# Two-layer decoder: mLSTM layer, differential attention layer, MLPs, adaptive norms

A Trainium2 kernel in Tile, and a series of changes to it. Each change is traced through the code, then its result is given.

The kernel runs an mLSTM layer of four heads over eight chunks of tokens and then a differential-attention layer of eight heads, each followed by an MLP. The large projections split both operands into two `F32R` parts and issue three matmuls per step into PSUM, which ScalarE and VectorE evacuate. The attention loop steps through `seq`, 64 pairs of head and query block, and issues `scores`, `combine` and `values` for different pairs in one iteration, and `subnorm` once a head's half is complete. Between them it resumes two generators: `chunks`, which stores the remaining V projection in `vdr`, and `project_a`, which projects token half 0 of the result; `done`, `goal` and `ready` pace the first, `begun` and `back` the second. Reads and writes of one buffer are ordered as the code writes them, and each tag's `bufs` limits how many of its tiles are live.

## The inputs

The reference program's inputs, by name, type and shape:

~~~text
x: float32 [1, 1024, 1024]
c: float32 [1, 1024]
positions: int32 [1, 1024]
ada_w: float32 [2, 1024, 6144]
ada_b: float32 [2, 6144]
norm_mix_g: float32 [2, 1024]
norm_mlp_g: float32 [2, 1024]
mlp_w_up: float32 [2, 1024, 4096]
mlp_w_down: float32 [2, 4096, 1024]
mlstm_w_in: float32 [1, 1024, 3080]
mlstm_b_gates: float32 [1, 2, 4]
mlstm_head_g: float32 [1, 1024]
mlstm_w_out: float32 [1, 1024, 1024]
kv_norm_g: float32 [1024]
kv_ada_w: float32 [1024, 2048]
kv_ada_b: float32 [2048]
kv_w: float32 [1024, 2048]
diff_w_q: float32 [1, 1024, 1024]
diff_lambda: float32 [1, 4, 64]
diff_subln_g: float32 [1, 128]
diff_w_out: float32 [1, 1024, 1024]
final_norm_g: float32 [1024]
~~~

## The kernel

This version passes the check below. Parts that the changes do not touch are left out, as marked.

~~~python
import math
from contextlib import ExitStack, nullcontext
import concourse.bass as bass
import concourse.tile as tile
from concourse import mybir
from concourse._compat import with_exitstack
F32 = mybir.dt.float32
F32R = mybir.dt.float32r
I32 = mybir.dt.int32
AF = mybir.ActivationFunctionType
ALU = mybir.AluOpType
AX = mybir.AxisListType
PSUM = bass.MemoryType.PSUM
DRAM = bass.MemoryType.DRAM
P = 128
T = 1024
D = 1024
NB = D // P
HT = 512
AH, DK, DV = 4, 128, 256
VW = DV + 2
NC = T // P
BH, BD, BV = 8, 64, 128
FFG = (6, 6, 5, 5, 5, 5)
AHEAD = 2
LAG = 1
OTB = 2
STEPS = "scnv"
FULL, PSTEP = 5, 2
ORDER = {(0, 8): (0, 1, 2, 3, 4, 5, 6, 7), (0, 4): (0, 1, 2, 3), (4, 8): (4, 5, 6, 7)}
WPRI = 300
LN_EXP = "natural_log_exp_and_others"
NG = 2 * AH
EPS = 1e-6
SUB_EPS = 1e-5
LAM_INIT = 0.8 - 0.6 * math.exp(-0.3 * (2 - 1))
BIG = 1e30
V_ADAB, V_KVB, V_NMIX, V_NMLP, V_KVN, V_FIN, V_HEAD, V_SUB, V_FREQ = 0, 96, 112, 128, 144, 152, 160, 168, 169
NVEC = 170
C_ID, C_ONE, C_NEG, C_TRI, C_LO, C_HI, C_LAST, C_CAUS = range(8)
CK = 3
@with_exitstack
def tile_yoco(ctx: ExitStack, tc: tile.TileContext, x, c, pos, cst, vec, bg, lp, ada,
              w_in, w_v0, w_v, w_o, w_mo, w_kv, w_vb, w_q, w_do, w_up, w_dn, out, stop=None):
    nc = tc.nc
    pe, act, dve, sp = nc.tensor, nc.scalar, nc.vector, nc.sync
    cp = ctx.enter_context(tc.tile_pool(name="cp", bufs=1))
    rawp = ctx.enter_context(tc.tile_pool(name="rawp", bufs=3))
    wp = ctx.enter_context(tc.tile_pool(name="wp", bufs=3))
    dr = ctx.enter_context(tc.tile_pool(name="dr", bufs=1, space=DRAM))
    pools = {}
    def gps():
        return pools["g"].tile([P, HT], F32, tag="g", name="gps")
    def nps():
        return pools["n"].tile([P, HT], F32, tag="n", name="nps")
    def ctile(shape, name, dt=F32):
        return cp.tile(shape, dt, tag=name, name=name)
    def f32(ap):
        return ap.bitcast(F32)
    silp = ExitStack()
    sil = silp.enter_context(tc.tile_pool(name="silp", bufs=1, side="right")).tile([P, D], F32, tag="sil", name="sil")
# ... lines 62 to 75 left out
    tdr = dr.tile([2, 8, T], F32, tag="tdr", name="tdr")
    xdr = dr.tile([P, 2, NB, HT], F32, tag="xdr", name="xdr")
    kdr = dr.tile([2, 2 * BH, BD, T], F32, tag="kdr", name="kdr")
    qdr = dr.tile([2 * BH, 2, BD, T], F32, tag="qdr", name="qdr")
    odr = dr.tile([2, BH, 2, P, HT], F32, tag="odr", name="odr")
    vdr = dr.tile([BH, P, NC, BV], F32, tag="vdr", name="vdr")
    def silu(dst, src, tmp):
        act.activation(tmp, src, AF.Sigmoid)
        dve.tensor_tensor(out=dst, in0=src, in1=tmp, op=ALU.mult)
    stmp = rawp.tile([P, D], F32, tag="raw", name="stmp")
    silu(sil, sil, stmp)
    with ExitStack() as ph:
        rp = ph.enter_context(tc.tile_pool(name="rp", bufs=1))
        w = T // 16
        pi = rp.tile([P, w], I32, tag="pi", name="pi")
        sp.dma_start(out=pi, in_=pos.rearrange("(c t) -> c t", t=w).partition_broadcast(8))
        ang = rp.tile([P, w], F32, tag="ang", name="ang")
        cos = rp.tile([P, w], F32, tag="cos", name="cos")
        sin = rp.tile([P, w], F32, tag="sin", name="sin")
        dve.tensor_copy(out=ang, in_=pi)
        dve.tensor_scalar(out=ang, in0=ang, scalar1=vc[:, V_FREQ:V_FREQ + 1], scalar2=None, op0=ALU.mult)
        MAGIC = 12582912.0
# ... lines 98 to 115 left out
    def ada_bias(n):
        dve.tensor_tensor(out=mod[:, n - 7:n + 1], in0=mod[:, n - 7:n + 1],
                          in1=vc[:, V_ADAB + n - 7:V_ADAB + n + 1], op=ALU.add)
    def ada_tile(n):
        r = rawp.tile([P, D], F32, tag="raw", name="adar")
        sp.dma_start(out=r, in_=ada[n])
        dve.tensor_tensor_reduce(r, r, sil, 1.0, 0.0, ALU.mult, ALU.add, mod[:, n:n + 1])
    pend = [n for n in range(16, 48)] + [n for n in range(96, 112)] + [n for n in range(48, 96)]
    def bgwork(k=1):
        for _ in range(k):
            if pend:
                n = pend.pop(0)
                ada_tile(n)
                if n % 8 == 7:
                    ada_bias(n)
    def mcol(l, which, nb):
        return mod[:, l * 48 + which * 8 + nb:l * 48 + which * 8 + nb + 1]
    def scale_cols(slot, sc0, g0):
        dve.scalar_tensor_tensor(acol[:, slot, :], mod[:, sc0:sc0 + 8], 1.0, vc[:, g0:g0 + 8], ALU.add, ALU.mult)
    def split(ph, pl, src):
        act.copy(out=ph, in_=src)
        dve.tensor_tensor(out=pl, in0=src, in1=f32(ph), op=ALU.subtract)
    def wload(src, shape, nbg=1):
        with tc.high_priority(offset=WPRI):
            r = rawp.tile(shape, F32, tag="raw", name="wraw")
            sp.dma_start(out=r, in_=src)
            h = wp.tile(shape, F32R, tag="wh", name="wh")
            l = wp.tile(shape, F32R, tag="wl", name="wl")
            split(h, l, r)
        bgwork(nbg)
        return h, l
    def mm3(ps, wh, wl, a, b, first, last):
        pe.matmul(ps, lhsT=wh, rhs=a, start=first, stop=False)
        pe.matmul(ps, lhsT=wh, rhs=b, start=False, stop=False)
        pe.matmul(ps, lhsT=wl, rhs=a, start=False, stop=last)
    def gemm(srcs, nk, ah, al, consume, nbg=1, halves=(0, 1), first=2, merged=False, hooks=None, pre=None,
             after=None, joint=False):
        sizes = [first]
        while sum(sizes) < len(srcs):
            sizes.append(min(2, len(srcs) - sum(sizes)))
        groups = [list(range(sum(sizes[:i]), sum(sizes[:i + 1]))) for i in range(len(sizes))]
        def load(g):
            return [wload(srcs[i], [P, nk, P], nbg(i) if callable(nbg) else nbg) for i in g]
        nxt = pre or load(groups[0])
        for gi, g in enumerate(groups):
            ws, n = nxt, len(g)
            if hooks and gi in hooks:
                hooks[gi]()
            if merged and gi == 0:
                passes = [[(h, i) for h in halves for i in range(n)]]
            else:
                passes = [[(halves[0], i) for i in range(n)]]
                if len(halves) == 1 and gi:
                    passes = [[(halves[0], i)] for i in range(n)]
                elif len(halves) == 2:
                    if gi == 0:
                        passes += [[(halves[1], i) for i in range(min(2, n))]] + [[(halves[1], i)] for i in range(2, n)]
                    else:
                        passes += [[(halves[1], i)] for i in range(n)]
            held = {}
            for pi, cells in enumerate(passes):
                for c in cells:
                    held[c] = gps()
                for k in range(nk):
                    for h, i in cells:
                        mm3(held[h, i], ws[i][0][:, k], ws[i][1][:, k], ah(h, k), al(h, k), k == 0, k == nk - 1)
                    if k == 0 and pi == 0 and gi + 1 < len(groups):
                        nxt = load(groups[gi + 1])
                for h in halves:
                    if joint and gi == 0 and (h, 0) in held and (h, 1) not in held:
                        continue
                    idx = sorted(i for hh, i in held if hh == h)
                    if idx:
                        consume(g[idx[0]], h, [held.pop((h, i)) for i in idx])
                        if after and idx[-1] == n - 1 and (gi, h) in after:
                            after[gi, h]()
    def yhk(half, k):
        return yh[:, half, k]
    def ylk(half, k):
        return yl[:, half, k]
    def token_steps(src, w, consume, nbg=1, hook=None, gate=nullcontext):
        ws = [wload(src[j], [P, 4, w], nbg) for j in range(2)]
        for tb in range(NC):
            ps = gps()[:, :w]
# ... lines 200 to 204 left out
                    pe.matmul(ps, lhsT=a, rhs=wh[:, k % 4], start=k == 0, stop=False)
                    pe.matmul(ps, lhsT=a, rhs=wl[:, k % 4], start=False, stop=False)
                    pe.matmul(ps, lhsT=b, rhs=wh[:, k % 4], start=False, stop=k == NB - 1)
            consume(tb, ps)
            yield
            if tb == 3 and hook:
                hook()
    def token_major(*args, **kw):
        for _ in token_steps(*args, **kw):
            pass
    def sumsq(np_, src, half, first):
        if first:
            act.activation(acc[half], src, AF.Square)
        else:
            s = np_.tile([P, HT], F32, tag="s", name="sq")
            act.activation(s, src, AF.Square)
            dve.tensor_tensor(out=acc[half], in0=acc[half], in1=s, op=ALU.add)
    def rstd_of(np_, half, ps=None):
# ... lines 223 to 225 left out
        v = np_.tile([P, HT], F32, tag="s", name="nv")
        q = np_.tile([P, HT], F32, tag="s", name="nq")
        r = np_.tile([P, HT], F32, tag=f"rb{half}", name="rb", bufs=1)
# ... lines 229 to 235 left out
    def modulate1(np_, xt, rb, half, k, a, b, on_act=False):
        z = np_.tile([P, HT], F32, tag="s", name="z")
        dve.tensor_tensor(out=z, in0=xt[:, half, k], in1=rb, op=ALU.mult)
        act.activation(yh[:, half, k], z, AF.Identity, bias=b, scale=a)
        if on_act:
            act.activation(z, z, AF.Identity, bias=b, scale=a)
        else:
            dve.tensor_scalar(out=z, in0=z, scalar1=a, scalar2=b, op0=ALU.mult, op1=ALU.add)
        dve.tensor_tensor(out=yl[:, half, k], in0=z, in1=f32(yh[:, half, k]), op=ALU.subtract)
    def modulate(np_, xt, rb, half, slot, shift):
        for k in range(NB):
            modulate1(np_, xt, rb, half, k, acol[:, slot, k:k + 1], shift(k), k % 2 == 1)
    def rstd_small(lp2, d1, n):
        r = lp2.tile([P, n], F32, tag="r", name="r")
        w2 = lp2.tile([P, n], F32, tag="w2", name="w2")
        act.activation(r, d1, AF.Ln)
        act.activation(r, r, AF.Exp, scale=-0.5)
        dve.tensor_tensor(out=w2, in0=r, in1=r, op=ALU.mult)
        dve.scalar_tensor_tensor(w2, w2, -0.5, d1, ALU.mult, ALU.mult)
        dve.scalar_tensor_tensor(r, w2, 1.5, r, ALU.add, ALU.mult)
        return r
    def load_x(xt, src):
        for half in range(2):
            for k in range(0, NB, 4):
                sp.dma_start(out=xt[:, half, k:k + 4], in_=src[:, half, k:k + 4])
    def finish(xt):
        for half in range(2):
            sp.dma_start(out=out[:, half], in_=xt[:, half])
    start = ExitStack()
    xp = start.enter_context(tc.tile_pool(name="xp", bufs=1, side="right"))
    np_ = start.enter_context(tc.tile_pool(name="np0", bufs=4, side="right"))
    pools["g"] = start.enter_context(tc.tile_pool(name="pg0", bufs=4, space=PSUM))
    pools["n"] = start.enter_context(tc.tile_pool(name="pn0", bufs=2, space=PSUM))
    xt = xp.tile([P, 2, NB, HT], F32, tag="x", name="x")
    with ExitStack() as ph:
        ap0 = ph.enter_context(tc.tile_pool(name="ap0", bufs=8))
        def ada_pair(k):
            for n in (k, 8 + k):
                r = ap0.tile([P, D], F32, tag="r", name="adar")
                sp.dma_start(out=r, in_=ada[n])
                dve.tensor_tensor_reduce(r, r, sil, 1.0, 0.0, ALU.mult, ALU.add, mod[:, n:n + 1])
            dve.tensor_tensor(out=mod[:, k:k + 9:8], in0=mod[:, k:k + 9:8],
                              in1=vc[:, V_ADAB + k:V_ADAB + k + 9:8], op=ALU.add)
            dve.scalar_tensor_tensor(acol[:, 0, k:k + 1], mod[:, 8 + k:9 + k], 1.0, vc[:, V_NMIX + k:V_NMIX + k + 1],
                                     ALU.add, ALU.mult)
        def norm0(half):
            ps = nps()
            for k in range(NB):
                q = np_.tile([P, HT], F32, tag="s", name="sq")
                act.activation(q, xt[:, half, k], AF.Square)
                pe.matmul(ps, lhsT=one, rhs=q, start=k == 0, stop=k == NB - 1)
            return rstd_of(np_, half, ps)
# ... lines 288 to 304 left out
    mp = mps.enter_context(tc.tile_pool(name="mp", bufs=1))
    qT = mp.tile([P, AH, T], F32, tag="qT", name="qT")
    kT = mp.tile([P, AH, T], F32, tag="kT", name="kT")
    gt = mp.tile([P, NC, NG], F32, tag="gt", name="gt")
    bgt = mp.tile([P, NG], F32, tag="bgt", name="bgt")
    sp.dma_start(out=bgt, in_=bg.partition_broadcast(P))
    cm = mp.tile([P, 8 - CK, P], F32, tag="cm", name="cm")
    sp.dma_start(out=cm, in_=cst[:, CK:])
    with start:
        def qk_out(g, half, pss):
            for i, ps in enumerate(pss):
                nb = g + i
                if nb < AH:
                    act.copy(out=qT[:, nb, half * HT:half * HT + HT], in_=ps)
                else:
                    act.mul(out=kT[:, nb - AH, half * HT:half * HT + HT], in_=ps, mul=float(DK ** -0.5))
# ... lines 321 to 323 left out
    vp = vps.enter_context(tc.tile_pool(name="vp", bufs=1, side="right"))
    va = vp.tile([P, NC, AH, VW], F32, tag="va", name="va")
    dve.memset(va[:, :, :, DV:], 1.0)
    def transposed(half, psum):
        for vb in range(NB):
            ps = psum(vb)
            h, v0 = vb // 2, (vb % 2) * P
            for q in range(4):
                pe.transpose(ps[:, q * P:(q + 1) * P], va[:, half * 4 + q, h, v0:v0 + P], ident)
            g = vc[:, V_HEAD + vb:V_HEAD + vb + 1]
            act.mul(out=yh[:, half, vb], in_=ps, mul=g)
            dve.scalar_tensor_tensor(yl[:, half, vb], ps, g, f32(yh[:, half, vb]), ALU.mult, ALU.subtract)
    with ExitStack() as ph:
        pools["g"] = ph.enter_context(tc.tile_pool(name="pg1", bufs=3, space=PSUM))
        pm = ph.enter_context(tc.tile_pool(name="pm", bufs=1, space=PSUM))
        def v_out(h):
            off = NG if h == 0 else 0
            def f(tb, ps):
                act.copy(out=va[:, tb, h, 0:DV], in_=ps[:, off:])
                if h == 0:
                    dve.tensor_tensor(out=gt[:, tb], in0=ps[:, 0:NG], in1=bgt, op=ALU.add)
            return f
        token_major(w_v0, DV + NG, v_out(0))
        def small(name):
            return mp.tile([P, NC, AH], F32, tag=name, name=name)
# ... lines 349 to 363 left out
        def flat(t):
            return t.rearrange("p c h -> p (c h)")
        with ExitStack() as ph1:
            trp = ph1.enter_context(tc.tile_pool(name="tr", bufs=1))
            rows = trp.tile([AH, 3, T], F32, tag="rows", name="rows")
            for j, src in enumerate((ic, lf)):
                for half in range(2):
                    ps = pm.tile([P, HT], F32, tag="mb", name="rps")
# ... lines 372 to 375 left out
            ps = pm.tile([P, HT], F32, tag="mb", name="mps")
            for q in range(NC):
                pe.transpose(ps[:, q * AH:(q + 1) * AH], rows[:, 2, q * P:(q + 1) * P], cs[0:AH, C_ID, 0:AH])
            dve.tensor_copy(out=flat(m), in_=ps[:, 0:NC * AH])
        lp2 = ph.enter_context(tc.tile_pool(name="lp2", bufs=2))
        ps = pm.tile([P, HT], F32, tag="mb", name="mps")
# ... lines 382 to 387 left out
        dve.tensor_copy(out=b0[:, 0], in_=nb0[:, 0])
        dve.tensor_tensor(out=b0[:, 1:], in0=nb0[:, 1:], in1=ml[:, 0:NC - 1], op=ALU.add)
        dve.tensor_tensor(out=me, in0=ml, in1=fe, op=ALU.subtract)
        dve.tensor_tensor(out=wsx, in0=u, in1=me, op=ALU.subtract)
# ... lines 392 to 395 left out
        def recurrence(h):
            C = None
            for half in range(2):
                chs = slice(half * 4, half * 4 + 4)
                tsl = [slice((half * 4 + q) * P, (half * 4 + q + 1) * P) for q in range(4)]
                q0 = 1 if half == 0 else 0
                mb = pm.tile([P, 4, P], F32, tag="mb", name="mb")
                for q in range(4):
                    pe.transpose(mb[:, q], mm[:, half * 4 + q, h:h + 1].to_broadcast([P, P]), ident)
                wi = lp2.tile([P, 4, P], F32, tag="wi", name="wi")
                dve.tensor_tensor(out=wi, in0=mb, in1=cm[:, C_CAUS - CK:C_CAUS - CK + 1].to_broadcast([P, 4, P]), op=ALU.add)
                qs = lp2.tile([P, 4, P], F32, tag="qs", name="qs")
# ... lines 408 to 414 left out
                sps = pm.tile([P, 4, P], F32, tag="s", name="sps")
# ... lines 416 to 418 left out
                kps = pm.tile([P, 4, P], F32, tag="k", name="kps")
                for q in range(4):
                    pe.transpose(kps[:, q], kT[:, h, tsl[q]], ident)
                kw = lp2.tile([P, 4, P], F32, tag="kw", name="kw")
                dve.tensor_tensor(out=kw, in0=kps, in1=wsx[:, chs, h].unsqueeze(2).to_broadcast([P, 4, P]), op=ALU.mult)
                ss = lp2.tile([P, 4], F32, tag="ss", name="ss")
                for q in range(4):
                    ch = half * 4 + q
                    ps = pm.tile([P, HT], F32, tag="h", name="hps")[:, :VW]
# ... lines 428 to 430 left out
                    if ch < NC - 1:
                        Cn = lp2.tile([P, VW], F32, tag="C", name="C")
                        st = pm.tile([P, HT], F32, tag="st", name="stps")[:, :VW]
                        pe.matmul(st, lhsT=kw[:, q], rhs=va[:, ch, h], start=True, stop=True)
                        if ch == 0:
                            dve.tensor_copy(out=Cn, in_=st)
                        else:
                            dve.scalar_tensor_tensor(Cn, C, wold[:, ch, h:h + 1], st, ALU.mult, ALU.add)
                        C = Cn
                    act.copy(out=va[:, ch, h], in_=ps)
                    jk = lp2.tile([P, DV], F32, tag="jk", name="jk", bufs=1)
                    act.activation(jk, va[:, ch, h, 0:DV], AF.Square, accum_out=ss[:, q:q + 1])
                den = va[:, chs, h, DV]
                d1 = lp2.tile([P, 4], F32, tag="d1", name="d1")
                dve.scalar_tensor_tensor(d1, den, -1.0, den, ALU.mult, ALU.max)
                dve.tensor_tensor(out=d1, in0=d1, in1=em[:, chs, h], op=ALU.max)
                dve.tensor_scalar(out=d1, in0=d1, scalar1=1e18, scalar2=None, op0=ALU.min)
                dve.scalar_tensor_tensor(d1, d1, EPS, d1, ALU.mult, ALU.mult)
                dve.scalar_tensor_tensor(d1, ss, 1.0 / DV, d1, ALU.mult, ALU.add)
                dve.tensor_scalar(out=d1, in0=d1, scalar1=1e-37, scalar2=None, op0=ALU.max)
                r = rstd_small(lp2, d1, 4)
                dve.tensor_tensor(out=va[:, chs, h, 0:DV], in0=va[:, chs, h, 0:DV],
                                  in1=r.unsqueeze(2).to_broadcast([P, 4, DV]), op=ALU.mult)
        def o_out(h):
            def f(tb, ps):
                s = lp2.tile([P, DV], F32, tag="os", name="os")
                sig[0] = act.activation(s, ps, AF.Sigmoid)
                dve.tensor_tensor(out=va[:, tb, h, 0:DV], in0=va[:, tb, h, 0:DV], in1=s, op=ALU.mult)
            return f
        sig = [None]
        for h in range(AH):
            recurrence(h)
            if h + 1 < AH:
                token_major(w_v[h], DV, v_out(h + 1))
        for h in range(AH):
            token_major(w_o[h], DV, o_out(h),
                        hook=(lambda: transposed(0, lambda vb: pm.tile([P, HT], F32, tag="mb" if vb % 2 else "s", name="tps")))
                        if h == AH - 1 else None)
        with tc.issue_after(sig[0].ins):
            act.preload_act_table_set(LN_EXP)
    mps.close()
    def residual(np_, xt, gcol, norm):
        def f(g, half, pss):
            for i, ps in enumerate(pss):
                nb = g + i
                dve.scalar_tensor_tensor(xt[:, half, nb], ps, gcol(nb), xt[:, half, nb], ALU.mult, ALU.add)
                if norm:
                    sumsq(np_, xt[:, half, nb], half, nb == 0)
        return f
    def mlp_norm(np_, l, xt, slot, half=0):
        def f():
            rb = rstd_of(np_, half)
            modulate(np_, xt, rb, half, slot, lambda k: mcol(l, 3, k))
        return f
    def mlp(np_, l, xt, slot, nbg, hook, before=None):
        mlp_norm(np_, l, xt, slot, 1)()
        with ExitStack() as ph:
            hp = ph.enter_context(tc.tile_pool(name=f"hp{l}", bufs=1))
            hh = hp.tile([P, 2, max(FFG), HT], F32R, tag="hh", name="hh")
            hl = hp.tile([P, 2, max(FFG), HT], F32R, tag="hl", name="hl")
            f0, d0 = 0, 0
            for gi, n in enumerate(FFG):
                def up_out(g, half, pss):
                    for i, ps in enumerate(pss):
                        j = g + i
                        r = np_.tile([P, HT], F32, tag="s", name="r")
                        act.activation(r, ps, AF.Relu)
                        act.activation(hh[:, half, j], r, AF.Square)
                        dve.tensor_tensor(out=r, in0=r, in1=r, op=ALU.mult)
                        dve.tensor_tensor(out=hl[:, half, j], in0=r, in1=f32(hh[:, half, j]), op=ALU.subtract)
                gemm([w_up[l, f0 + j] for j in range(n)], NB, yhk, ylk, up_out, nbg if gi else lambda i: nbg * (0, 0, 0, 3, 3, 2)[i],
                     first=2 if gi else 3)
                if gi == len(FFG) - 1 and before:
                    before()
                srcs = []
                for nb in range(NB):
                    srcs.append(w_dn[l, d0:d0 + P * P * n].rearrange("(p k c) -> p k c", p=P, k=n))
                    d0 += P * P * n
                last = gi == len(FFG) - 1
                res = residual(np_, xt, lambda nb: mcol(l, 5, nb), last)
                for halves in (((0,), (1,)) if last else ((0, 1),)):
                    gemm(srcs, n, lambda half, k: hh[:, half, k], lambda half, k: hl[:, half, k], res,
                         0 if last else nbg, halves, hooks={1: hook} if hook and halves == (1,) else None)
                f0 += n
    def resident(ph, name):
        xp = ph.enter_context(tc.tile_pool(name="xp" + name, bufs=1))
        np_ = ph.enter_context(tc.tile_pool(name="np" + name, bufs=4))
        pools["g"] = ph.enter_context(tc.tile_pool(name="pg" + name, bufs=4, space=PSUM))
        pools["n"] = ph.enter_context(tc.tile_pool(name="pn" + name, bufs=3, space=PSUM))
        return xp.tile([P, 2, NB, HT], F32, tag="x", name="x"), np_
    l0 = ExitStack()
    xt, np_ = resident(l0, "1")
    def project0(half, hooks):
        gemm([w_mo[n] for n in range(8)], NB, yhk, ylk, residual(np_, xt, lambda nb: mcol(0, 2, nb), True), 0, (half,),
             hooks=hooks)
    load_x(xt, x)
    project0(0, {1: lambda: transposed(1, lambda vb: nps())})
    if stop != 1:
        scale_cols(1, 32, V_NMLP)
        norm1 = mlp_norm(np_, 0, xt, 1)
    project0(1, {1: norm1} if stop != 1 else None)
    vps.close()
    if stop == 1:
# ... lines 534 to 538 left out
    def q_norm(half):
        def f():
            kvn[half] = rstd_of(np_, half)
            modulate(np_, xt, kvn[half], half, 3, lambda k: mcol(1, 0, k))
            sp.dma_start(out=xdr[:, half], in_=xt[:, half])
        return f
    if stop != 2:
        l0hook = q_norm(0)
    mlp(np_, 0, xt, 1, 1, l0hook if stop != 2 else None, lambda: scale_cols(3, 48 + 8, V_NMIX + 8))
    if stop == 2:
        finish(xt)
# ... lines 550 to 554 left out
    scr = rps.enter_context(tc.tile_pool(name="scr", bufs=2, side="right"))
    cos = scr.tile([P, T], F32, tag="cos", name="cos", bufs=1)
    sin = scr.tile([P, T], F32, tag="sin", name="sin", bufs=1)
    for j, t in enumerate((cos, sin)):
        sp.dma_start(out=t, in_=tdr[j].partition_broadcast(16))
    def rope_out(dst, scale):
        def f(g, half, pss):
            tsl = slice(half * HT, half * HT + HT)
            def store(nb, src, sc):
                h = scr.tile([P, HT], F32R, tag="sh", name="sh")
                l = scr.tile([P, HT], F32R, tag="sl", name="sl")
                if sc != 1.0:
                    act.mul(out=h, in_=src, mul=sc)
                    dve.scalar_tensor_tensor(l, src, sc, f32(h), ALU.mult, ALU.subtract)
                else:
                    split(h, l, src)
                for s, t in ((0, h), (1, l)):
                    sp.dma_start(out=dst(s)[:, nb * 8:nb * 8 + 8, tsl], in_=f32(t))
            if g == 0:
                a, b = pss[:2]
                r1 = scr.tile([P, HT], F32, tag="r1", name="r1", bufs=1)
                r2 = scr.tile([P, HT], F32, tag="r2", name="r2", bufs=1)
                t = scr.tile([P, HT], F32, tag="t", name="t", bufs=1)
# ... lines 578 to 585 left out
                for i, ps in enumerate(pss[2:]):
                    store(2 + i, ps, scale)
            else:
                for i, ps in enumerate(pss):
                    store(g + i, ps, scale)
        return f
    def v_store(cc, scr):
        def f(tb, ps):
            v = scr.tile([P, 2, BV], F32, tag="sv", name="sv")
            act.copy(out=v, in_=ps.rearrange("p (h v) -> p h v", h=2))
            for j in range(2):
                sp.dma_start(out=vdr[2 * cc + j, :, tb], in_=v[:, j])
        return f
    q_out = rope_out(lambda s: qdr[:, s], float(BD ** -0.5))
    scale_cols(2, 104, V_KVN)
    q_norm(1)()
    def kv_norm(half):
        return lambda: modulate(np_, xt, kvn[half], half, 2, lambda k: mod[:, 96 + k:97 + k])
    gemm([w_q[n] for n in range(8)], NB, yhk, ylk, q_out, first=3, joint=True,
         after={(3, 0): kv_norm(0), (3, 1): kv_norm(1)})
# ... lines 606 to 611 left out
    with ExitStack() as ph:
        lamp = ph.enter_context(tc.tile_pool(name="lamp", bufs=1))
        lpt = lamp.tile([P, 4, BD], F32, tag="lpt", name="lpt")
        sp.dma_start(out=lpt, in_=lp.partition_broadcast(P))
        lam = lamp.tile([P, 2], F32, tag="lam", name="lam")
# ... lines 617 to 623 left out
    with ExitStack() as ph:
        kp = ph.enter_context(tc.tile_pool(name="kp", bufs=2))
        ap_ = ph.enter_context(tc.tile_pool(name="ap", bufs=2))
        psc = ph.enter_context(tc.tile_pool(name="psc", bufs=2, space=PSUM))
        pt = ph.enter_context(tc.tile_pool(name="pt", bufs=2, space=PSUM))
        pools["g"] = ph.enter_context(tc.tile_pool(name="pf", bufs=2, space=PSUM))
        heads, units, lead = {}, {}, [None]
        def load(h, b0, b1):
            ka, kb, qs = [], [], []
            qt, kt = slice(b0 * P, b1 * P), slice(0, b1 * P)
            for f in range(2):
                g = 2 * h + f
                a = kp.tile([P, T], F32R, tag=f"ka{f}", name="ka")
                b = kp.tile([P, T], F32R, tag=f"kb{f}", name="kb")
                q = kp.tile([P, T], F32R, tag=f"q{f}", name="q")
# ... lines 639 to 642 left out
                ka.append(a)
                kb.append(b)
                qs.append(q)
            heads[h] = dict(ka=ka, kb=kb, qs=qs)
        def load_v(h, b0, b1):
            heads[h]["v"] = kp.tile([P, NC, BV], F32, tag="v", name="v")
            sp.dma_start(out=heads[h]["v"][:, 0:b1], in_=vdr[h, :, 0:b1])
        def scores(h, qb):
            H = heads[h]
            n = qb + 1
            if ("ls", qb // 4) not in H:
                H["ls", qb // 4] = ap_.tile([P, 2, 4], F32, tag="ls", name="ls", bufs=6)
            ls, pp = H["ls", qb // 4], []
            both = psc.tile([P, 2, HT], F32, tag="sc", name="sc") if n <= 4 else None
            mx = ap_.tile([P, 2], F32, tag="mx", name="mx", bufs=4)
            for f in range(2):
                ps = both[:, f] if n <= 4 else psc.tile([P, T], F32, tag="sc", name="sc")
                lq = H["qs"][f][:, qb * P:qb * P + P]
                for k0 in range(0, n * P, HT):
                    k1 = min(n * P, k0 + HT)
                    last = k1 == n * P
                    lead[0] = pe.matmul(ps[:, k0:k1], lhsT=lq, rhs=H["ka"][f][:, k0:k1], start=True, stop=False)
                    pe.matmul(ps[:, k0:k1], lhsT=lq, rhs=H["kb"][f][:, k0:k1], start=False, stop=not last)
                pe.matmul(ps[:, n * P - P:n * P], lhsT=identr, rhs=negr, start=False, stop=True)
                if n > 4:
                    dve.tensor_reduce(out=mx[:, f:f + 1], in_=ps[:, 0:n * P], axis=AX.X, op=ALU.max, negate=True)
                elif f == 1:
                    dve.tensor_reduce(out=mx, in_=both[:, :, 0:n * P], axis=AX.X, op=ALU.max, negate=True)
                pp.append(ps)
            pf = [ap_.tile([P, T], F32, tag=f"p{f}", name="pf", bufs=AHEAD + 1 - f * (AHEAD - 1)) for f in range(2)]
            for f in range(2):
                act.activation(pf[f][:, 0:n * P], pp[f][:, 0:n * P], AF.Exp, bias=mx[:, f:f + 1],
                               accum_out=ls[:, f, qb % 4:qb % 4 + 1])
            units[h, qb] = pf, ls
        def combine(h, qb):
            H = heads[h]
            n, j = qb + 1, qb % 4
            (p0, p1), ls = units.pop((h, qb))
            cc = ap_.tile([P, 1], F32, tag="cc", name="cc", bufs=4)
            dve.reciprocal(cc, ls[:, 1, j:j + 1])
            dve.scalar_tensor_tensor(cc, ls[:, 0, j:j + 1], nlam, cc, ALU.mult, ALU.mult)
            dve.scalar_tensor_tensor(p0[:, 0:n * P], p1[:, 0:n * P], cc, p0[:, 0:n * P], ALU.mult, ALU.add)
            at = ap_.tile([P, NC, P], F32, tag="at", name="at")
            for k0 in range(0, n, 4):
                k1 = min(n, k0 + 4)
                ps = pt.tile([P, 4, P], F32, tag="tp", name="tps")
                for k in range(k0, k1):
                    pe.transpose(ps[:, k - k0], p0[:, k * P:k * P + P], ident)
                act.copy(out=at[:, k0:k1], in_=ps[:, 0:k1 - k0])
            units[h, qb] = at, ls
        def values(h, qb):
            H = heads[h]
            n, j = qb + 1, qb % 4
            at, ls = units.pop((h, qb))
            if ("o", qb // 4) not in H:
                H["o", qb // 4] = ap_.tile([P, 4, BV], F32, tag="o32", name="o32", bufs=3), ap_.tile(
                    [P, 4], F32, tag="ss", name="ss", bufs=4), []
            o32, ss, seen = H["o", qb // 4]
            ps = gps()[:, 0:BV]
            for k in range(n):
                pe.matmul(ps, lhsT=at[:, k], rhs=H["v"][:, k], start=k == 0, stop=k == n - 1)
            act.copy(out=o32[:, j], in_=ps)
            sq = ap_.tile([P, BV], F32, tag="sq", name="sq")
            act.activation(sq, o32[:, j], AF.Square, accum_out=ss[:, j:j + 1])
            seen.append(qb)
            return (o32, ss, ls) if len(seen) == 4 else None
        def subnorm(direct, h, half, o32, ss, ls):
            v = ap_.tile([P, 4], F32, tag="v", name="v")
            dve.scalar_tensor_tensor(v, ls[:, 0], SUB_EPS, ls[:, 0], ALU.mult, ALU.mult)
            dve.scalar_tensor_tensor(v, ss, 1.0 / BV, v, ALU.mult, ALU.add)
            r = rstd_small(ap_, v, 4)
            dve.tensor_tensor(out=o32, in0=o32, in1=r.unsqueeze(2).to_broadcast([P, 4, BV]), op=ALU.mult)
            ps = pt.tile([P, HT], F32, tag="tp", name="rps")
            for qb in range(4):
                pe.transpose(ps[:, qb * P:qb * P + P], o32[:, qb], ident)
            if direct:
                act.mul(out=yh[:, half, h], in_=ps, mul=gsub)
                dve.scalar_tensor_tensor(yl[:, half, h], ps, gsub, f32(yh[:, half, h]), ALU.mult, ALU.subtract)
                return
            oh = ap_.tile([P, HT], F32R, tag="ot", name="oh", bufs=OTB)
            ol = ap_.tile([P, HT], F32R, tag="ot", name="ol", bufs=OTB)
            act.mul(out=oh, in_=ps, mul=gsub)
            dve.scalar_tensor_tensor(ol, ps, gsub, f32(oh), ALU.mult, ALU.subtract)
            for j, t in enumerate((oh, ol)):
                sp.dma_start(out=odr[half, h, j], in_=f32(t))
        def reload(half, h):
            for j, t in enumerate((yh, yl)):
                sp.dma_start(out=f32(t[:, half, h]), in_=odr[half, h, j])
        def chunks():
            for cc in range(1, 4):
                yield from token_steps(w_vb[cc], 256, v_store(cc, ap_))
        def project_a():
            nxt = wload(w_do[0], [P, NB, P], 0)
            for nb in range(NB):
                wh, wl = nxt
                xs = ap_.tile([P, HT], F32, tag="ot", name="xs", bufs=OTB)
                sp.dma_start(out=xs, in_=xdr[:, 0, nb])
                ps = gps()
                for k in range(NB):
                    mm3(ps, wh[:, k], wl[:, k], yhk(0, k), ylk(0, k), k == 0, k == NB - 1)
                    if k == 0 and nb + 1 < NB:
                        nxt = wload(w_do[nb + 1], [P, NB, P], 0)
                dve.scalar_tensor_tensor(xs, ps, mcol(1, 2, nb), xs, ALU.mult, ALU.add)
                sp.dma_start(out=xdr[:, 0, nb], in_=xs)
                if nb == 0:
                    act.activation(acc[0], xs, AF.Square)
                else:
                    s = ap_.tile([P, HT], F32, tag="ot", name="xq", bufs=OTB)
                    act.activation(s, xs, AF.Square)
                    dve.tensor_tensor(out=acc[0], in0=acc[0], in1=s, op=ALU.add)
                yield
        jobs = [(h, 0, NC) for h in range(FULL)]
        jobs += [(h, q0, q0 + 4) for q0 in (0, 4) for h in range(FULL, BH)]
        seq = [(h, qb) for h, q0, q1 in jobs for qb in ORDER[q0, q1]]
        load_at, v_at, due, n = {}, {}, [(0, 0)], 0
        for j, (h, q0, q1) in enumerate(jobs[1:]):
            ln = jobs[j][2] - jobs[j][1]
            load_at[n + 1] = (h, q0, q1)
            v_at[n + ln - 2] = (h, q0, q1)
            if h >= 2 and due[-1][1] < (h // 2 - 1) * NC + q1:
                due.append((n + ln - 2, (h // 2 - 1) * NC + q1))
            n += ln
        def goal(i):
            for (i0, g0), (i1, g1) in zip(due, due[1:]):
                if i0 <= i <= i1:
                    return g0 + (g1 - g0) * (i - i0) // (i1 - i0)
            return due[-1][1]
        load(*jobs[0])
        load_v(*jobs[0])
        for i in range(AHEAD):
            scores(*seq[i])
        norms, back, begun = [], ([], []), []
        fill, proj, done = chunks(), project_a(), 0
        ready = (20, 24)
        for i in range(len(seq) + 2 + LAG):
            while done < goal(i):
                next(fill, None)
                done += 1
                if done == ready[1]:
                    for _ in fill:
                        pass
            if i in v_at:
                load_v(*v_at[i])
            for half in range(2):
                if back[half] and done >= ready[half]:
                    reload(*back[half].pop(0))
            if i in load_at:
                load(*load_at[i])
            def do_scores():
                if i + AHEAD < len(seq):
                    scores(*seq[i + AHEAD])
            def do_combine():
                if i < len(seq):
                    combine(*seq[i])
            def do_norms():
                while norms and norms[0][0] < i - LAG:
                    nrm = norms.pop(0)[1:]
                    direct = done >= ready[nrm[1]]
                    subnorm(direct, *nrm)
                    if not direct:
                        back[nrm[1]].append((nrm[1], nrm[0]))
                    if nrm[0] == BH - 1 and nrm[1] == 0:
                        begun.append(i)
            def do_values():
                if 0 < i <= len(seq):
                    h, qb = seq[i - 1]
                    r = values(h, qb)
                    if r:
                        norms.append((i, h, qb // 4) + r)
            for step in STEPS:
                dict(s=do_scores, c=do_combine, n=do_norms, v=do_values)[step]()
            if begun and i > begun[0] and not back[0] and (i - begun[0]) % PSTEP == 0:
                next(proj, None)
        while back[1]:
            reload(*back[1].pop(0))
        for _ in proj:
            pass
    with ExitStack() as ph:
# ... lines 821 to 823 left out
        def project1(half, hooks):
            gemm([w_do[n] for n in range(8)], NB, yhk, ylk, residual(np_, xt, lambda nb: mcol(1, 2, nb), True), 0,
                 (half,), hooks=hooks)
        project1(1, {1: mlp_norm(np_, 1, xt, 4)} if stop != 3 else None)
        if stop == 3:
            finish(xt)
            return
        def final(half):
            rb = rstd_of(np_, half)
            for k in range(NB):
                dve.scalar_tensor_tensor(xt[:, half, k], xt[:, half, k], vc[:, V_FIN + k:V_FIN + k + 1], rb,
                                         ALU.mult, ALU.mult)
                sp.dma_start(out=out[:, half, k], in_=xt[:, half, k])
        mlp(np_, 1, xt, 4, 0, lambda: final(0))
        final(1)
def _layout(inputs):
# ... lines 840 to 843 left out
    def cont(v):
        return np.ascontiguousarray(v)
    def station(w):
        n = w.shape[1] // P
        return cont(w.reshape(NB, P, n, P).transpose(2, 1, 0, 3))
    def moving(w, cols):
        n = w.shape[1] // cols
        return cont(w.reshape(2, 4, P, n, cols).transpose(3, 0, 2, 1, 4))
    def col(v):
        return v.reshape(-1, P).T
# ... lines 854 to 879 left out
    o["w_in"] = station(w[:, 0:1024])
    o["w_v0"] = moving(np.concatenate([w[:, 3072:3080], w[:, 1024:1280]], axis=1), DV + NG)[0]
    o["w_v"] = moving(w[:, 1280:2048], DV)
    o["w_o"] = moving(w[:, 2048:3072], DV)
    o["w_mo"] = station(a["mlstm_w_out"][0])
    def rotated(w):
        return w.reshape(D, 2 * BH, 8, 8).transpose(0, 2, 1, 3).reshape(D, D)
# ... lines 887 to 890 left out
    o["w_do"] = station(a["diff_w_out"][0])
    o["w_up"] = np.stack([station(a["mlp_w_up"][l]) for l in range(2)])
    dn = []
    for l in range(2):
        r, parts = 0, []
        for n in FFG:
            g = a["mlp_w_down"][l][r * P:(r + n) * P].reshape(n, P, NB, P).transpose(2, 1, 0, 3)
            parts.append(g.reshape(-1))
            r += n
        dn.append(np.concatenate(parts))
    o["w_dn"] = np.stack(dn)
    return o
_INS = ["x", "c", "pos", "cst", "vec", "bg", "lp", "ada", "w_in", "w_v0", "w_v", "w_o", "w_mo", "w_kv", "w_vb",
        "w_q", "w_do", "w_up", "w_dn"]
_OUT = (P, 2, NB, HT)
def kernel(**inputs):
# ... lines 907 to 912 left out
    for name in _INS:
        v = np.ascontiguousarray(laid[name])
        arrays[f"in_{name}_dram"] = v
        args.append(nc.dram_tensor(f"in_{name}_dram", v.shape, mybir.dt.from_np(v.dtype), kind="ExternalInput").ap())
    args.append(nc.dram_tensor("out_0_dram", _OUT, F32, kind="ExternalOutput").ap())
# ... lines 918 to 923 left out
~~~

## The check

Each version is built for the chip and then run in the instruction-level simulator with its race detector on. The run must end, and the outputs must be finite and agree with the reference within bounds. A version can fail by a data race (a PSUM bank conflict among them), a semaphore race, a deadlock, NaN or inf, wrong values, a read of memory that it has not written, or a refusal by the build. The simulator fills memory that was never written with NaN and refuses most reads of bytes that still belong to an earlier tile. Tile gives a tile its slot at its first write; tiles of one tag take their slots in the order in which the code first writes them, while other ready work may be reordered; a deadlock over slots is found when the kernel is built.

## Change 1, to the kernel above

~~~diff
--- before.py
+++ after.py
@@ -205,8 +205,9 @@
                     pe.matmul(ps, lhsT=a, rhs=wh[:, k % 4], start=k == 0, stop=False)
                     pe.matmul(ps, lhsT=a, rhs=wl[:, k % 4], start=False, stop=False)
                     pe.matmul(ps, lhsT=b, rhs=wh[:, k % 4], start=False, stop=k == NB - 1)
+                if k % 2:
+                    yield
             consume(tb, ps)
-            yield
             if tb == 3 and hook:
                 hook()
     def token_major(*args, **kw):
~~~

The change makes `token_steps` yield after every second `k`, four times per token block, instead of once after `consume`, and leaves `goal` and `ready` as they were. Two things are to be checked: whether every block of `vdr` that `load_v` reads has been stored by an earlier-issued `v_store`, and whether all `token_steps` reads of `yh[:, 0]` and `yl[:, 0]` are issued before `subnorm` or `reload` overwrites them.

`v_store(1, ap_)` fills `vdr[2]` and `vdr[3]`, one `tb` block per `consume`. Job (2, 0, 8) gives `v_at[14]` and the `due` entry (14, 8): at `i` = 14 the loop resumes `fill` until `done` is 8, then issues `load_v(2, 0, 8)`, which reads `vdr[2, :, 0:8]`. With yields at `k` = 1, 3, 5 and 7, eight resumptions span two blocks, and the eighth stops at `k` = 7 of `tb` = 1, ahead of `consume(tb, ps)`. Only `tb` = 0 has been stored. The other seven stores are written after the load and are ordered behind it, so the load takes in seven blocks that nothing has written.

`ready[0]` is 20, and `done` reaches 20 at `i` = 42, now after five blocks of `cc` = 1. `reload(*back[half].pop(0))` then begins to overwrite `yh[:, 0]` and `yl[:, 0]`, while `cc` = 2 and 3 are issued only by the drain at `done` = 24, `i` = 54. That is a second fault, but the load of head 2 lies 28 iterations earlier and is met first.

Verdict: it produces NaN or inf.

Result: the version produced NaN or inf.

~~~text
NonfiniteError: vdr_89 has 114688 nan elements, 87.5%
~~~

## Change 2, to the kernel above

~~~diff
--- before.py
+++ after.py
@@ -23,10 +23,9 @@
 BH, BD, BV = 8, 64, 128
 FFG = (6, 6, 5, 5, 5, 5)
 AHEAD = 2
-LAG = 1
 OTB = 2
 STEPS = "scnv"
-FULL, PSTEP = 5, 2
+FULL, PSTEP = 5, 4
 ORDER = {(0, 8): (0, 1, 2, 3, 4, 5, 6, 7), (0, 4): (0, 1, 2, 3), (4, 8): (4, 5, 6, 7)}
 WPRI = 300
 LN_EXP = "natural_log_exp_and_others"
@@ -205,8 +204,9 @@
                     pe.matmul(ps, lhsT=a, rhs=wh[:, k % 4], start=k == 0, stop=False)
                     pe.matmul(ps, lhsT=a, rhs=wl[:, k % 4], start=False, stop=False)
                     pe.matmul(ps, lhsT=b, rhs=wh[:, k % 4], start=False, stop=k == NB - 1)
+                if k % 2:
+                    yield
             consume(tb, ps)
-            yield
             if tb == 3 and hook:
                 hook()
     def token_major(*args, **kw):
@@ -742,6 +742,7 @@
                     mm3(ps, wh[:, k], wl[:, k], yhk(0, k), ylk(0, k), k == 0, k == NB - 1)
                     if k == 0 and nb + 1 < NB:
                         nxt = wload(w_do[nb + 1], [P, NB, P], 0)
+                    yield
                 dve.scalar_tensor_tensor(xs, ps, mcol(1, 2, nb), xs, ALU.mult, ALU.add)
                 sp.dma_start(out=xdr[:, 0, nb], in_=xs)
                 if nb == 0:
@@ -750,7 +751,6 @@
                     s = ap_.tile([P, HT], F32, tag="ot", name="xq", bufs=OTB)
                     act.activation(s, xs, AF.Square)
                     dve.tensor_tensor(out=acc[0], in0=acc[0], in1=s, op=ALU.add)
-                yield
         jobs = [(h, 0, NC) for h in range(FULL)]
         jobs += [(h, q0, q0 + 4) for q0 in (0, 4) for h in range(FULL, BH)]
         seq = [(h, qb) for h, q0, q1 in jobs for qb in ORDER[q0, q1]]
@@ -759,8 +759,8 @@
             ln = jobs[j][2] - jobs[j][1]
             load_at[n + 1] = (h, q0, q1)
             v_at[n + ln - 2] = (h, q0, q1)
-            if h >= 2 and due[-1][1] < (h // 2 - 1) * NC + q1:
-                due.append((n + ln - 2, (h // 2 - 1) * NC + q1))
+            if h >= 2 and due[-1][1] < (h // 2 - 1) * 32 + q1 * 4:
+                due.append((n + ln - 2, (h // 2 - 1) * 32 + q1 * 4))
             n += ln
         def goal(i):
             for (i0, g0), (i1, g1) in zip(due, due[1:]):
@@ -773,8 +773,8 @@
             scores(*seq[i])
         norms, back, begun = [], ([], []), []
         fill, proj, done = chunks(), project_a(), 0
-        ready = (20, 24)
-        for i in range(len(seq) + 2 + LAG):
+        ready = (80, 96)
+        for i in range(len(seq) + 2):
             while done < goal(i):
                 next(fill, None)
                 done += 1
@@ -795,8 +795,8 @@
                 if i < len(seq):
                     combine(*seq[i])
             def do_norms():
-                while norms and norms[0][0] < i - LAG:
-                    nrm = norms.pop(0)[1:]
+                while norms:
+                    nrm = norms.pop(0)
                     direct = done >= ready[nrm[1]]
                     subnorm(direct, *nrm)
                     if not direct:
@@ -808,11 +808,12 @@
                     h, qb = seq[i - 1]
                     r = values(h, qb)
                     if r:
-                        norms.append((i, h, qb // 4) + r)
+                        norms.append((h, qb // 4) + r)
             for step in STEPS:
                 dict(s=do_scores, c=do_combine, n=do_norms, v=do_values)[step]()
-            if begun and i > begun[0] and not back[0] and (i - begun[0]) % PSTEP == 0:
-                next(proj, None)
+            if begun and i > begun[0] and not back[0]:
+                for _ in range(PSTEP):
+                    next(proj, None)
         while back[1]:
             reload(*back[1].pop(0))
         for _ in proj:
~~~

The change makes `token_steps` yield four times per block, ahead of `consume`, and `project_a` once per `k`, scales `due`, `ready` and `PSTEP` to match, and removes `LAG`. Two things are to be checked: whether each `load_v` is issued after the `v_store` of every `vdr` block it reads, and whether the two `pf` slots suffice for accumulators that `token_steps` and `project_a` hold across yields beside those of `values`.

`v_store(1, ap_)` fills `vdr[2]`, one `tb` block per `consume`. The `due` entry for `load_v(2, 0, 8)` is (14, 32), so `fill` has been resumed 32 times when that load is issued. Each block yields at `k` = 1, 3, 5 and 7, and the fourth yield stands ahead of `consume(tb, ps)`; a block's store is issued by the resumption that follows. Thirty-two resumptions issue the matmuls of eight blocks but the stores of `tb` = 0 to 6 only. The store of `tb` = 7 belongs to resumption 33, behind the load in written order, so the load reads a block of `vdr[2]` never written.

The accumulator of `token_steps` now lives across yields, and `values` uses the other "g" slot, freed by `act.copy(out=o32[:, j], in_=ps)` without a further "g" tile. Head 7's half 0 reaches `subnorm` at `i` = 53, so `project_a` starts at `i` = 54, after that iteration's `done` = 96 has drained `fill`. One held accumulator and one of `values` fit two slots; the fault is the load.

Verdict: it produces NaN or inf.

Result: the version produced NaN or inf.

~~~text
NonfiniteError: vdr_89 has 16384 nan elements, 12.5%
~~~

## Change 3, to the kernel above

~~~diff
--- before.py
+++ after.py
@@ -773,8 +773,8 @@
             scores(*seq[i])
         norms, back, begun = [], ([], []), []
         fill, proj, done = chunks(), project_a(), 0
-        ready = (20, 24)
-        for i in range(len(seq) + 2 + LAG):
+        ready = (80, 96)
+        for i in range(len(seq) + 2):
             while done < goal(i):
                 next(fill, None)
                 done += 1
~~~

The change raises `ready` from (20, 24) to (80, 96) and shortens the attention loop by `LAG` iterations, leaving `due`, `goal` and the test in `do_norms` as they were. Two things are to be checked: whether every entry of `back[0]` is reloaded into `yh` and `yl` before `project_a` reads them, and whether every entry appended to `norms` reaches `subnorm` before the loop ends.

`done` rises only under `while done < goal(i)`, and the last `due` entry is (54, 24), so it ends at 24. `done >= ready[half]` and `direct = done >= ready[nrm[1]]` now ask for 80 or 96 and are false at every `i`. All eight half-0 calls of `subnorm` therefore go to `odr` and into `back[0]`. Nothing empties that list: the reload in the loop is gated, and the one after it serves `while back[1]`. `not back[0]` also holds `project_a` until `for _ in proj`, where `mm3` reads `yh[:, 0]` and `yl[:, 0]` as `kv_norm(0)` left them, finite but not the attention output. Every half-0 token is projected from the wrong operand.

The last pair, `seq[63]`, goes through `values` at `i` = 64 and appends (64, 7, 1). `norms[0][0] < i - LAG` needs `i` = 66, but `range(len(seq) + 2)` ends at 65. Head 7 of half 1 never reaches `subnorm`, so its part of `yh[:, 1]` is not written either, a second and smaller fault; the half-0 gate already fails at `i` = 42, where `done` is 20.

Verdict: it gives wrong values.

Result: the version gave wrong values.

~~~text
output 0 (1, 1024, 1024): relative error 2.853e-01 (under 2e-2 is asked for); farthest at (0, 333, 727): 9.573979377746582 for -1.0978394746780396
~~~

## Change 4, to the kernel above

~~~diff
--- before.py
+++ after.py
@@ -23,10 +23,9 @@
 BH, BD, BV = 8, 64, 128
 FFG = (6, 6, 5, 5, 5, 5)
 AHEAD = 2
-LAG = 1
 OTB = 2
 STEPS = "scnv"
-FULL, PSTEP = 5, 2
+FULL, PSTEP = 5, 4
 ORDER = {(0, 8): (0, 1, 2, 3, 4, 5, 6, 7), (0, 4): (0, 1, 2, 3), (4, 8): (4, 5, 6, 7)}
 WPRI = 300
 LN_EXP = "natural_log_exp_and_others"
@@ -742,6 +741,7 @@
                     mm3(ps, wh[:, k], wl[:, k], yhk(0, k), ylk(0, k), k == 0, k == NB - 1)
                     if k == 0 and nb + 1 < NB:
                         nxt = wload(w_do[nb + 1], [P, NB, P], 0)
+                    yield
                 dve.scalar_tensor_tensor(xs, ps, mcol(1, 2, nb), xs, ALU.mult, ALU.add)
                 sp.dma_start(out=xdr[:, 0, nb], in_=xs)
                 if nb == 0:
@@ -750,7 +750,6 @@
                     s = ap_.tile([P, HT], F32, tag="ot", name="xq", bufs=OTB)
                     act.activation(s, xs, AF.Square)
                     dve.tensor_tensor(out=acc[0], in0=acc[0], in1=s, op=ALU.add)
-                yield
         jobs = [(h, 0, NC) for h in range(FULL)]
         jobs += [(h, q0, q0 + 4) for q0 in (0, 4) for h in range(FULL, BH)]
         seq = [(h, qb) for h, q0, q1 in jobs for qb in ORDER[q0, q1]]
@@ -759,8 +758,8 @@
             ln = jobs[j][2] - jobs[j][1]
             load_at[n + 1] = (h, q0, q1)
             v_at[n + ln - 2] = (h, q0, q1)
-            if h >= 2 and due[-1][1] < (h // 2 - 1) * NC + q1:
-                due.append((n + ln - 2, (h // 2 - 1) * NC + q1))
+            if h >= 2 and due[-1][1] < (h // 2 - 1) * 32 + q1 * 4:
+                due.append((n + ln - 2, (h // 2 - 1) * 32 + q1 * 4))
             n += ln
         def goal(i):
             for (i0, g0), (i1, g1) in zip(due, due[1:]):
@@ -773,8 +772,8 @@
             scores(*seq[i])
         norms, back, begun = [], ([], []), []
         fill, proj, done = chunks(), project_a(), 0
-        ready = (20, 24)
-        for i in range(len(seq) + 2 + LAG):
+        ready = (80, 96)
+        for i in range(len(seq) + 2):
             while done < goal(i):
                 next(fill, None)
                 done += 1
@@ -795,8 +794,8 @@
                 if i < len(seq):
                     combine(*seq[i])
             def do_norms():
-                while norms and norms[0][0] < i - LAG:
-                    nrm = norms.pop(0)[1:]
+                while norms:
+                    nrm = norms.pop(0)
                     direct = done >= ready[nrm[1]]
                     subnorm(direct, *nrm)
                     if not direct:
@@ -808,11 +807,12 @@
                     h, qb = seq[i - 1]
                     r = values(h, qb)
                     if r:
-                        norms.append((i, h, qb // 4) + r)
+                        norms.append((h, qb // 4) + r)
             for step in STEPS:
                 dict(s=do_scores, c=do_combine, n=do_norms, v=do_values)[step]()
-            if begun and i > begun[0] and not back[0] and (i - begun[0]) % PSTEP == 0:
-                next(proj, None)
+            if begun and i > begun[0] and not back[0]:
+                for _ in range(PSTEP):
+                    next(proj, None)
         while back[1]:
             reload(*back[1].pop(0))
         for _ in proj:
~~~

The change makes `project_a` yield once per `k`, advances it `PSTEP` = 4 steps per iteration, multiplies the `due` and `ready` counts by four, and removes `LAG`, while `token_steps` still yields once per block. Two things are to be checked: whether `done` still guarantees the `vdr` stores and `yh` reads that `load_v` and `subnorm` rely on, and whether `xs` and `ps`, held across yields, leave enough "ot" and "g" slots.

`token_steps` calls `consume(tb, ps)` before its yield, so each resumption of `fill` issues one whole block and its `vdr` store; there are 24. `due` now starts (0, 0), (14, 32), so `goal(11)` is 32 * 11 // 14 = 25: all 24 blocks are issued by `i` = 11, and later `next(fill, None)` calls do nothing. The first `load_v` that needs them, head 2, is at `i` = 14. Writes to `yh[:, 0]` wait for `done` >= 80, at `i` = 42, long behind the last `token_steps` read.

Only a `subnorm` that is not direct takes `oh` and `ol`. The last is head 4, half 1, at `i` = 41. Head 7's half 0 is normalised at `i` = 53, so `project_a` starts at 54; from there `done` is 96 and every `subnorm` is direct. "ot" then serves `xs` and `xq` alone: at `nb` = 1 `xq` takes the slot of the first `xs`, freed by its store and `AF.Square`, and each later tile takes a slot freed by the store and `AF.Square` of an earlier `xs` or by the add that reads an earlier `xq`. In "g", one `ps` of `project_a` is held, and `values` frees its own with `act.copy`, so two slots suffice. Without `LAG`, head 7's half 1 is appended to `norms` at `i` = 64 and normalised at `i` = 65, the last iteration.

Verdict: it passes the check.

Result: the version passed the check.

## Change 5, on top of change 4

~~~diff
--- before.py
+++ after.py
@@ -25,7 +25,7 @@
 AHEAD = 2
 OTB = 2
 STEPS = "scnv"
-FULL, PSTEP = 5, 4
+FULL, PSTEP = 4, 4
 ORDER = {(0, 8): (0, 1, 2, 3, 4, 5, 6, 7), (0, 4): (0, 1, 2, 3), (4, 8): (4, 5, 6, 7)}
 WPRI = 300
 LN_EXP = "natural_log_exp_and_others"
~~~

The change lowers `FULL` from 5 to 4, so head 4 is also processed in two halves and `jobs`, `seq`, `due` and the start of `project_a` shift. Two things are to be checked: whether `xs`, `xq`, `oh` and `ol` can take the two "ot" slots in written order without a circular wait, and whether `yh[:, 0]` and `yl[:, 0]` hold all eight heads before `project_a` reads them.

With `FULL` = 4 the last `due` entries are (38, 80) and (54, 96). Head 7's half 0 is `seq` 44 to 47: `values` closes it at `i` = 48, `subnorm` runs at 49, and `project_a` advances four steps per iteration from 50. Its ninth step, at `i` = 52, ends `nb` = 0 and loads `xs` for `nb` = 1. Head 4's half 1, `seq` 48 to 51, reaches `subnorm` at `i` = 53, where `goal` is 80 + 16 * 15 // 16 = 95, below `ready[1]` = 96, so it takes `oh` and `ol`.

The written order on "ot" is `xs` of 0, `xs` of 1, `oh`, `ol`, `xq` of 1. `oh` gets the first slot and `xs` of 1 has the second. `ol` waits for either. `oh` must be read by the instruction that writes `ol`; `xs` must be read by `act.activation(s, xs, AF.Square)`, whose `s` is `xq`, behind `ol`. The circle is closed.

`yh[:, 0]` itself is complete: heads 0 to 4 reload at `i` = 38 to 42, heads 5, 6 and 7 arrive directly at 41, 45 and 49.

Verdict: it deadlocks.

Result: the version deadlocked.

~~~text
DeadlockException: Deadlock detected!
Tile ol_13590 (needed by I-13592, InstTensorScalarPtr from kernel.py::724) is waiting for a slot of tag 'ot' of pool 'ap' (bufs=2); all of that tag's slots are held by oh_13589, xs_13502.
Tile gps_13900 (needed by I-13901, InstMatmult from kernel.py::702) is waiting for a slot of tag 'g' of pool 'pf' (bufs=2); all of that tag's slots are held by gps_13675, gps_13809.
Tile wh_14241 (needed by I-14243, InstTensorCopy from kernel.py::135) is waiting for a slot of tag 'wh' (without tag= or offset=, a tile's tag is its name) of pool 'wp' (bufs=3); all of that tag's slots are held by wh_13815, wh_13984, wh_14114.
Tile wraw_14404 (needed by I-14405, InstDMACopy from kernel.py::140) is waiting for a slot of tag 'raw' of pool 'rawp' (bufs=3); all of that tag's slots are held by wraw_14239, wraw_14384, wraw_14390.
[cut]
~~~

## Change 6, on top of change 4

~~~diff
--- before.py
+++ after.py
@@ -25,7 +25,7 @@
 AHEAD = 2
 OTB = 2
 STEPS = "scnv"
-FULL, PSTEP = 5, 4
+FULL, PSTEP = 4, 4
 ORDER = {(0, 8): (0, 1, 2, 3, 4, 5, 6, 7), (0, 4): (0, 1, 2, 3), (4, 8): (4, 5, 6, 7)}
 WPRI = 300
 LN_EXP = "natural_log_exp_and_others"
@@ -204,8 +204,9 @@
                     pe.matmul(ps, lhsT=a, rhs=wh[:, k % 4], start=k == 0, stop=False)
                     pe.matmul(ps, lhsT=a, rhs=wl[:, k % 4], start=False, stop=False)
                     pe.matmul(ps, lhsT=b, rhs=wh[:, k % 4], start=False, stop=k == NB - 1)
+                if k % 2:
+                    yield
             consume(tb, ps)
-            yield
             if tb == 3 and hook:
                 hook()
     def token_major(*args, **kw):
~~~

The change lowers `FULL` from 5 to 4, splitting head 4 into two halves, and makes `token_steps` yield four times per block, ahead of `consume`, instead of once after it. Two things are to be checked: whether each `load_v` is issued after the `v_store` of every `vdr` block it reads, and whether `xs`, `xq`, `oh` and `ol` can take the two "ot" slots in written order without a circular wait.

`load_v(2, 0, 8)` is issued at `i` = 14 with `done` = 32. Four yields per block make that eight blocks, but the 32nd resumption stops at `k` = 7 of `tb` = 7, ahead of `consume(tb, ps)`, so `vdr[2, :, 7]` is read before any store to it. That is a fault for the simulator; slots are settled earlier, at the build.

`begun` is set at `i` = 49 by head 7's half 0, `seq` 44 to 47, and `project_a` takes four steps per iteration from 50. Its ninth step, at `i` = 52, writes `xs` of `nb` = 1. At `i` = 53 head 4's half 1, `seq` 48 to 51, reaches `subnorm` with `done` = 95 against `ready[1]` = 96, so `oh` and `ol` come next on "ot", ahead of `xq` of `nb` = 1. `oh` and `xs` fill the two slots. `ol` needs one; `oh` stays until the instruction writing `ol` has read it; `xs` stays until `act.activation(s, xs, AF.Square)` reads it, and that `s` is `xq`, which stands behind `ol`. No slot can be freed.

Verdict: it deadlocks.

Result: the version deadlocked.

~~~text
DeadlockException: Deadlock detected!
Tile ol_13580 (needed by I-13582, InstTensorScalarPtr from kernel.py::725) is waiting for a slot of tag 'ot' of pool 'ap' (bufs=2); all of that tag's slots are held by oh_13579, xs_13486.
Tile gps_13900 (needed by I-13901, InstMatmult from kernel.py::703) is waiting for a slot of tag 'g' of pool 'pf' (bufs=2); all of that tag's slots are held by gps_13675, gps_13809.
Tile wh_14241 (needed by I-14243, InstTensorCopy from kernel.py::135) is waiting for a slot of tag 'wh' (without tag= or offset=, a tile's tag is its name) of pool 'wp' (bufs=3); all of that tag's slots are held by wh_13815, wh_13984, wh_14114.
Tile wraw_14404 (needed by I-14405, InstDMACopy from kernel.py::140) is waiting for a slot of tag 'raw' of pool 'rawp' (bufs=3); all of that tag's slots are held by wraw_14239, wraw_14384, wraw_14390.
[cut]
~~~
